# A change to a kernel

A Trainium2 kernel in raw Bass. Each change is traced through the code before it is run; then its result is given, and at the end why.

## The inputs

From the reference program:

~~~python
D_MODEL = 1024
BATCH = 1
SEQ = 1024
DEPTH = 1
D_MIX = D_MODEL
ATT_HEADS = 8
HEAD_DIM = 64
D_ATT = ATT_HEADS * HEAD_DIM
D_CONV = D_MIX - D_ATT
DILATED_PATTERNS = ((128, 1), (512, 4), (2048, 16))
ROPE_THETA = 500000.0
ROT_DIM = HEAD_DIM // 4
CONV_WIDTH = 31
N_MEM = 256
XATT_HEADS = 4
XATT_HEAD_DIM = D_MODEL // XATT_HEADS
D_FF = 4 * D_MODEL
D_IN = 3 * D_ATT + 2 * D_CONV
EPS = 1e-6
NEG_INF = -1e30
GRID_W = 64
N_ATT_HEADS = 8
ATT_HEAD_DIM = 64
D_ATT_2 = N_ATT_HEADS * ATT_HEAD_DIM
WIN_H_MAX = 8
WIN_W = 16
Q_BLOCK_W = 16
KV_BLOCK_W = Q_BLOCK_W + WIN_W
N_COL_BLOCKS = GRID_W // Q_BLOCK_W
D_REC = D_MODEL
N_REC_BLOCKS = 16
REC_BLOCK = D_REC // N_REC_BLOCKS
CONV_W = 4
LRU_C = 8.0
N_DIR = 2
D_FF_2 = 4 * D_MODEL
D_IN_2 = 3 * D_ATT_2 + 2 * D_REC + 2 * D_MODEL
SPLITS = [int(v) for v in np.cumsum([D_ATT_2, D_ATT_2, D_ATT_2, D_REC, D_REC, D_MODEL])]
_drawn_inputs = setup_inputs
def setup_inputs(seed=0):
    out = dict(first_inputs(seed))
    for name, value in second_inputs(seed + 1).items():
        if name != "x":
            out[name + "_2"] = value
    return out
def setup_inputs(seed=0):
    import zlib
    import numpy as np
    out = dict(_drawn_inputs(seed))
    spreads = {}
    factors = {'norm_mix_g': 4.801,
     'conv_ln_g': 3.589,
     'conv_ln_b': 3.203,
     'norm_x_g': 8.0,
     'norm_mem_g': 8.0,
     'norm_mlp_g': 7.876,
     'rpb_2': 56.895,
     'b_rg_a_2': 28.092,
     'b_rg_i_2': 8.0}
    for name, (base, spread) in spreads.items():
        noise = np.random.default_rng([zlib.crc32(name.encode()), seed]).standard_normal(out[name].shape)
        drawn = base * np.exp(spread * noise) if base else spread * noise
        out[name] = __import__('jax').numpy.asarray(drawn.astype(out[name].dtype))
    for name, factor in factors.items():
        out[name] = (out[name] * factor).astype(out[name].dtype)
    return out
~~~

## The kernel

This version passes the check below. Parts that the changes do not touch are left out, as marked.

~~~python
from contextlib import ExitStack, contextmanager
import numpy as np
import concourse.bass as bass
from concourse import mybir
F32 = mybir.dt.float32
F32R = mybir.dt.float32r
ALU = mybir.AluOpType
ACT = mybir.ActivationFunctionType
AX = mybir.AxisListType
P = 128
SEQ = 1024
D = 1024
KB = D // P
TT = SEQ // P
HALF = 512
HEADS = 8
DH = 64
D_ATT = HEADS * DH
D_CONV = D - D_ATT
CONV_BLOCKS = D_CONV // P
TAPS = 31
MID = (TAPS - 1) // 2
N_MEM = 256
X_HEADS = 4
X_DH = D // X_HEADS
# ... lines 26 to 29 left out
ROUNDS = {}
_at = 0
for _name, _n in (("glu", 4), ("qkv", 6), ("w_out", 4), ("xq", 4), ("xk", 4), ("xv", 4), ("xo", 4),
                  ("ff", 32), ("rec_in", 8), ("rec_out", 8), ("qkv2", 6), ("att_out", 8),
                  ("w_out2", 4), ("ff2", 32)):
    ROUNDS[_name] = _at
# ... lines 36 to 39 left out
for _name, _n in (("mix_g", KB), ("x_g", KB), ("mem_g", KB), ("mlp_g", KB), ("final_g", KB), ("ln1_g", KB), ("ln2_g", KB),
                  ("lnf_g", KB), ("conv_w", TAPS * CONV_BLOCKS), ("conv_b", 4), ("conv_ln_g", 4),
                  ("conv_ln_b", 4), ("b_in", 44), ("rec_conv_w", REC_TAPS * KB), ("rec_conv_b", KB),
                  ("b_rg_a", 16), ("b_rg_i", 16), ("lam", 16)):
    PARAMS[_name] = _at
    _at += _n
N_PARAMS = _at
B_Q, B_K, B_V, B_U, B_Y, B_GA, B_GR = 0, 4, 8, 12, 20, 28, 36
MASK_W = 2 * SEQ - P
# ... lines 49 to 54 stand in the diff
    def value(self):
        v = self.count
        for term in self.loops:
            v = term + v
        return v
    def __call__(self, instruction):
        instruction.then_inc(self.sem, 1)
        self.count += 1
        self.engine.wait_ge(self.sem, self.value())
def parts_before(tiles):
    before = [0]
    for st in range(16):
# ... lines 67 to 69 left out
def loop(engine, start, end, per_turn):
    before = {t: t.count for t in per_turn}
    with engine.Fori(start, end) as i:
        for t, n in per_turn.items():
            t.loops.append(i * n - start * n if start else i * n)
        yield i
        for t, n in per_turn.items():
            assert t.count - before[t] == n, (t.sem, "counts per turn:", t.count - before[t], "not", n)
            t.loops.pop()
    for t, n in per_turn.items():
        t.count = before[t] + n * (end - start)
def build(nc, io):
    with ExitStack() as ctx:
# ... lines 83 to 85 left out
        KIB4 = 4096
        def at(name, offset, shape, dtype=F32):
            return nc.alloc_sbuf_tensor_at(name, [P] + list(shape), dtype, offset=BASE + offset)
        o_a, o_b, o_h = 0, 65536, 131072
# ... lines 90 to 92 left out
        o_acc = o_rstd + KIB4
        o_t = o_acc + KIB4
        o_const = o_t + 3 * KIB4
        A_hi, A_lo = at("A_hi", o_a, [KB, SEQ], F32R), at("A_lo", o_a + 32768, [KB, SEQ], F32R)
        B_hi, B_lo = at("B_hi", o_b, [KB, SEQ], F32R), at("B_lo", o_b + 32768, [KB, SEQ], F32R)
        H = at("H", o_h, [KB, SEQ])
# ... lines 99 to 101 left out
        rstd = at("rstd", o_rstd, [SEQ])
        acc = at("acc", o_acc, [SEQ])
        T = [at(f"t{i}", o_t + i * KIB4, [SEQ]) for i in range(3)]
        par = at("par", o_const, [N_PARAMS])
        o = o_const + 4 * N_PARAMS + (-4 * N_PARAMS) % 32
        ident = at("ident", o, [P])
# ... lines 108 to 116 stand in the diff
        V, O = at("V", o_b + 32768, [TT, D_ATT]), at("O", o_b + 49152, [TT, D_ATT])
        U = at("U", o_h, [CONV_BLOCKS, SEQ])
# ... lines 119 to 127 stand in the diff
        XV = at("XV", o_a + 57344, [2, D])
        MSQ = at("MSQ", o_a + 49152, [KB, N_MEM])
        macc, mstd = at("macc", o_a + 57344, [N_MEM]), at("mstd", o_a + 58368, [N_MEM])
        MT = at("MT", o_t, [KB, N_MEM])
        XP = [at(f"XP{i}", o_t + 1024 * i, [N_MEM]) for i in range(2)]
        XPT = [at(f"XPT{i}", o_a + 32768 + 8192 * i, [2, SEQ]) for i in range(2)]
        RU, RC = T[1], at("RU", o_h, [SEQ])
        R_ = [at(f"R{i}", o_h + KIB4 * (1 + i), [SEQ]) for i in range(2)]
        I_ = [at(f"I{i}", o_h + KIB4 * (3 + i), [SEQ]) for i in range(2)]
        Z_ = [at(f"Z{i}", o_h + KIB4 * (5 + i), [SEQ]) for i in range(2)]
        WG = [at(f"WG{i}", o_h + KIB4 * 7 + 2048 * i, [4, P]) for i in range(2)]
        BE = [[at(f"BE{k}{i}", (o_t if k else o_h) + KIB4 * i, [16, GRID_W]) for i in range(2)] for k in range(2)]
# ... lines 140 to 143 left out
        QZ2 = [at(f"QZ2_{i}", o_h + 23552 + 512 * i, [P]) for i in range(2)]
        CM = at("CM", o_h + 24576, [GRID_W])
        RM = at("RM", o_h + 24832, [NB_ROWS, GRID_W])
        psum = ctx.enter_context(nc.psum_tensor("psum", [P, 8 * HALF], F32))
        PJ = [psum[:, 1024 * s:1024 * s + 1024] for s in range(2)]
        PX = psum[:, 2048:4096]
# ... lines 150 to 158 stand in the diff
                 "wg0 wg1 r_conv r_scan r_gates r_sig r_z r_sq r_root r_y r_out r_hi r_lo "
                 "g_sig mixed_out0 mixed_out1 mixed_in0 mixed_in1 att_sum split_hi split_lo x_back2 "
                 "b2_done v2_turned v2_copied bias_in0 bias_in1 masks2 "
                 "scores2 masked2 probs2 probs_t2 copied_t2 pv2 attended2 staged2 "
                 "o2_turned o2_hi o2_lo "
                 "y_ready y_out lam_exp lam_ready b2_free act_chain dve_chain pool_chain").split()
        S = {n: sem(n) for n in names}
# ... lines 166 to 172 left out
        def wait_job(eng, q, s):
            eng.wait_ge(S["products"], 2 * q + s + 1)
        def f32(t):
            return t.bitcast(F32)
        def wait_split(eng, q, s, kind):
            if kind == "memory":
                eng.wait_ge(S["memory_split"], 2 * q + (s + 1 - 2 * ROUNDS["xk"]))
# ... lines 180 to 224 left out
        def _(pool):
            chain, hi_split = Tally(pool, S["pool_chain"]), Tally(pool, S["hi_split"])
            pool.wait_ge(S["params"], 80)
            pool.memset(eps, EPS).then_inc(S["zeroed"], 1)
            def split(q, s, lo=True):
                pool.wait_ge(raw_in[s], 16 * q + 16)
                if not (isinstance(q, int) and q == 0):
                    pool.wait_ge(S["products"], 2 * q + s - 1)
                pool.tensor_tensor(small[:, 12:13], ident[:, 0:1], ident[:, 0:1], ALU.mult)
                hi = pool.tensor_scalar(w_hi[:, s], raw[:, s], 1.0, 1.0, ALU.mult, ALU.mult)
                if not lo:
                    hi_split(hi)
                    return
                chain(hi)
                pool.tensor_tensor(w_lo[:, s], raw[:, s], f32(w_hi[:, s]), ALU.subtract).then_inc(S["w_split"], 1)
            def splits(start, end):
                if start == 0:
                    split(0, 0)
                    split(0, 1)
                    start = 1
                with loop(pool, start, end, {chain: 2}) as q:
                    split(q, 0)
                    split(q, 1)
            def zero_stages(stages):
                for i in range(2):
                    chain(pool.memset(stages[i][:], 0.0))
            def stage_queries(stages, qt, staged, scores):
                with loop(pool, 0, 4, {chain: 0, staged: 16}) as m:
                    for t in range(TT):
                        for h in range(2):
                            st = 2 * t + h
                            if st >= 2:
                                pool.wait_ge(scores, 16 * m + (st - 1))
                            rows = slice(DH * h, DH * h + DH)
                            pool.tensor_tensor(small[rows, 12:13], ident[rows, 0:1], ident[rows, 0:1], ALU.mult)
                            src = qt[rows, bass.ds(m, 1), P * t:P * t + P].rearrange("p a b -> p (a b)")
# ... lines 261 to 271 stand in the diff
            splits(ROUNDS["xo"], ROUNDS["qkv2"] + 6)
            pool.wait_ge(S["r_lo"], KB)
            pool.wait_ge(S["b2_done"], 12)
            zero_stages(QZ2)
            stage_queries(QZ2, Q, Tally(pool, S["staged2"]), S["scores2"])
            splits(ROUNDS["att_out"], N_ROUNDS)
        @block.tensor
        def _(pe):
            split_by = ["early"]
            def job(q, s, x, kblocks=KB, order=None, ready=None, width=SEQ, turned=False):
# ... lines 282 to 286 left out
                if turned:
                    for r in range(width // P):
                        for k in order:
                            for i, (a, b) in enumerate(((hi, w_hi), (lo, w_hi), (hi, w_lo))):
                                last = pe.matmul(PJ[s][:, P * r:P * r + P], a[:, k, P * r:P * r + P], b[:, s, k, :],
                                                 start=(k == order[0] and i == 0), stop=(k == order[-1] and i == 2))
                    last.then_inc(S["products"], 1)
                    return
                step = min(width, HALF)
                for k in order:
                    if ready and ready[1][k] is not None:
                        pe.wait_ge(ready[0], ready[1][k])
                    for i, (w, b) in enumerate(((w_hi, hi), (w_hi, lo), (w_lo, hi))):
                        for c in range(0, width, step):
                            last = pe.matmul(PJ[s][:, c:c + step], w[:, s, k, :], b[:, k, c:c + step],
                                             start=(k == 0 and i == 0), stop=(k == kblocks - 1 and i == 2))
                if order[-1] == kblocks - 1:
                    last.then_inc(S["products"], 1)
# ... lines 305 to 316 left out
            def norm_stats(n):
                def run():
                    pe.wait_ge(S["norm_acc"], 8 * n + 8)
# ... lines 320 to 323 left out
                    for h in range(2):
                        last = pe.matmul(PX[:, HALF * h:HALF * h + HALF], ones_d[:], acc[:, HALF * h:HALF * h + HALF],
                                         start=True, stop=True)
                    last.then_inc(S["stats"], 1)
# ... lines 328 to 333 left out
            with pe.Fori(0, 2) as mm:
                def turn(i):
                    g = 6 * mm + i
                    pe.wait_ge(free[i % 2], 3 * mm + (ROUNDS["qkv"] + i // 2 + 1))
                    if i % 3 == 0:
                        if i == 3:
                            pe.wait_ge(S["v_copied"], 2 * mm + 1)
                        for t in range(TT):
                            last = pe.transpose(PX[:, P * t:P * t + P], T[i % 2][:, P * t:P * t + P], ident[:])
                    else:
                        r = {1: 0, 2: 1, 4: 2, 5: 3}[i]
                        if r:
                            pe.wait_ge(S["roped"], 4 * mm + r)
                        for h in range(2):
                            last = pe.matmul(PX[:, 1024 + HALF * h:1024 + HALF * h + HALF], rot[:],
                                             T[i % 2][:, HALF * h:HALF * h + HALF], start=True, stop=True)
                    last.then_inc(S["turned"], 1)
# ... lines 351 to 355 left out
                pe.wait_ge(S["v_copied"], 2 * mm + 2)
            def attention(kt, v, stages, probs_buf, pt_buf, first, tiles, sems):
                staged, scores, masked, probs, probs_t, copied_t, pv, attended = (S[n] for n in sems)
                pb = parts_before(tiles)
                def head_pair(m, more=True):
                    def score(st, m=m):
                        t, h = st // 2, st % 2
                        pe.wait_ge(staged, 16 * m + (st + 1))
                        if st >= 2:
                            pe.wait_ge(masked, 16 * m + (st - 1))
                        w = P * tiles[t]
                        for c in range(0, w, HALF):
                            n = min(HALF, w - c)
                            keys = kt[:, bass.ds(m, 1), P * first[t] + c:P * first[t] + c + n].rearrange("p a b -> p (a b)")
                            last = pe.matmul(PJ[h][:, c:c + n], stages[h][:], keys, start=True, stop=True)
                        last.then_inc(scores, 1)
                    def turn(st):
                        t, h = st // 2, st % 2
                        pe.wait_ge(probs, 16 * m + (st + 1))
                        for part in range((tiles[t] + 3) // 4):
                            for k in range(4 * part, min(4 * part + 4, tiles[t])):
                                last = pe.transpose(PX[:, P * k:P * k + P], probs_buf[h][:, P * k:P * k + P], ident[:])
                            last.then_inc(probs_t, 1)
                    def values(st):
                        t, h = st // 2, st % 2
                        pe.wait_ge(copied_t, pb[16] * m + pb[st + 1])
                        if st >= 2:
                            pe.wait_ge(attended, 16 * m + (st - 1))
                        for k in range(tiles[t]):
                            vals = v[:, first[t] + k, bass.ds(2 * DH * m + DH * h, DH)]
                            last = pe.matmul(PX[:, 1024 + HALF * h:1024 + HALF * h + DH], pt_buf[h][:, k, :], vals,
                                             start=(k == 0), stop=(k == tiles[t] - 1))
                        last.then_inc(pv, 1)
                    if isinstance(m, int) and m == 0:
                        score(0)
                    for st in range(16):
                        if st < 15:
                            score(st + 1)
                        elif more:
                            pe.wait_ge(masked, 16 * m + 15)
                            score(0, m + 1)
                        if st:
                            values(st - 1)
                        turn(st)
                    values(15)
                    pe.wait_ge(masked, 16 * m + 16)
                head_pair(0)
                with pe.Fori(1, 3) as m:
# ... lines 404 to 412 stand in the diff
                                 start=True, stop=True)
            last.then_inc(S["ln_mean"], 1)
            def turn_output(done, lo_done):
                for m in range(4):
                    if m >= 2:
                        pe.wait_ge(lo_done, m - 1)
# ... lines 419 to 431 stand in the diff
            for s in range(2):
                job(q0, s, A, order=[4, 5, 6, 7], ready=(S["ln_lo"], [None] * 4 + [1, 2, 3, 4]))
            with pe.Fori(q0 + 1, q0 + 4) as q:
                job(q, 0, A)
                job(q, 1, A)
            q0 = ROUNDS["xq"]
# ... lines 438 to 442 left out
            pe.matmul(PX[:, 1024:1024 + N_MEM], ones_d[:], macc[:], start=True, stop=True).then_inc(S["m_stat"], 1)
# ... lines 444 to 449 left out
            rounds("xk", 4, (MH, ML), width=N_MEM)
# ... lines 451 to 455 left out
            def x_score(i):
# ... lines 457 to 459 left out
                for k in range(2):
                    last = pe.matmul(PJ[i % 2][:, 0:N_MEM], XQ[:, 2 * h + k, P * t:P * t + P], XKT[:, 2 * h + k, :],
                                     start=(k == 0), stop=(k == 1))
                last.then_inc(S["x_scores"], 1)
            def x_turn(i):
# ... lines 465 to 467 left out
                for k in range(2):
                    last = pe.transpose(PX[:, HALF * (i % 2) + P * k:HALF * (i % 2) + P * k + P],
                                        XP[i % 2][:, P * k:P * k + P], ident[:])
                last.then_inc(S["x_turned"], 1)
            def x_values(g, f):
# ... lines 473 to 476 left out
                for k in range(2):
                    last = pe.matmul(PX[:, 1024 + HALF * f:1024 + HALF * f + HALF],
                                     XV[:, k, X_DH * h + P * f:X_DH * h + P * f + P], XPT[h % 2][:, k, c:c + HALF],
                                     start=(k == 0), stop=(k == 1))
                last.then_inc(S["x_pv"], 1)
# ... lines 482 to 506 left out
            def rec_round(m, slot, first=False):
# ... lines 508 to 514 left out
                for d in range(2):
                    for g in range(2):
                        if d or not first:
                            pe.wait_ge(S["r_sig"], 4 * m + (2 * d + g - 1))
                        for h in range(2):
                            last = pe.matmul(PX[:, 1024 * g + HALF * h:1024 * g + HALF * h + HALF],
                                             WG[slot][:, 2 * d + g, :], RU[:, HALF * h:HALF * h + HALF],
                                             start=True, stop=True)
                        last.then_inc(S["r_gates"], 1)
# ... lines 524 to 535 left out
            with pe.Fori(0, 2) as mm:
                def turn_v(i):
                    pe.wait_ge(S["b2_done"], 6 * mm + (i + 1))
                    if i == 3:
                        pe.wait_ge(S["v2_copied"], 2 * mm + 1)
                    for t in range(TT):
                        last = pe.transpose(PX[:, P * t:P * t + P], T[2][:, P * t:P * t + P], ident[:])
                    last.then_inc(S["v2_turned"], 1)
# ... lines 544 to 549 left out
            attention(K, V, QZ2, P2, PT2, NB_FIRST, NB_TILES,
                      ("staged2", "scores2", "masked2", "probs2", "probs_t2", "copied_t2", "pv2", "attended2"))
            turn_output(S["o2_turned"], S["o2_lo"])
# ... lines 553 to 560 left out
            rounds("w_out2", 4, A, ready=(S["split_lo"], [k + 1 for k in range(KB)]))
            mlp("ff2", B, A, 4, 1)
            norm_stats(5)()
        @block.scalar
        def _(act):
            chain = Tally(act, S["act_chain"])
# ... lines 567 to 573 stand in the diff
                act.wait_ge(free[s], q + 1)
            def norm_block(n, m, gain, hi=None):
                if hi is not None:
                    scale = ln1_gain[:, bass.ds(m, 1)] if gain == "ln1_g" else pcol(gain, m)
                    tallies["norm_hi"](act.activation(block_of(hi, m), block_of(H, m), ACT.Copy, scale=scale))
                if not (isinstance(m, int) and n == 0 and m == 0):
                    act.wait_ge(S["norm_acc"], m + 8 * n)
                take_waits()
                if n == 3:
                    tallies["sq2"](act.activation(T[0][:], block_of(H, m), ACT.Square, scale=pcol("final_g", m)))
                    take_waits()
                tallies["norm_sq"](act.activation(T[2][:], block_of(H, m), ACT.Square))
            def norm_std(n):
                act.wait_ge(S["stats"], n + 1)
                tallies["std"](act.activation(rstd[:], PX[:, 0:SEQ], ACT.Sqrt, bias=eps))
            act.wait_ge(S["params"], 80)
            act.wait_ge(S["zeroed"], 1)
            lam = par[:, PARAMS["lam"]:PARAMS["lam"] + 16]
            tallies["lam_exp"](act.activation(T[0][:, 0:16], lam, ACT.Abs))
            tallies["lam_exp"](act.activation(T[0][:, 0:16], T[0][:, 0:16], ACT.Exp, scale=-1.0))
# ... lines 594 to 598 left out
            act.wait_ge(S["norm_acc"], 8)
            act.wait_ge(S["norm_lo"], 8)
# ... lines 601 to 605 left out
            def store_conv(tile, n):
                act.wait_ge(S["conv_done"], n)
                tallies["conv_stored"](act.activation(block_of(U, tile), cacc[:], ACT.Copy))
            with loop(act, 0, 2, {tallies["v_copied"]: 2, tallies["conv_stored"]: 1}) as mm:
                for i in range(2):
                    act.wait_ge(S["turned"], 6 * mm + (3 * i + 1))
                    dst = V[:, :, bass.ds(2 * P * mm + P * i, P)]
                    tallies["v_copied"](act.activation(dst, PX[:, 0:SEQ].rearrange("p (t c) -> p t c", c=P), ACT.Copy))
                store_conv(mm, mm + 1)
            act.wait_ge(S["roped"], 8)
            act.dma_start(MK[:], io["dilated_mask"]).then_inc(S["mask_in"], 16)
            def soft_step(m, st, tiles, scale, probs_buf, pt_buf, sems):
                t, h = st // 2, st % 2
                masked, probs_t, pv = (S[n] for n in sems[:3])
                probs, copied_t = tallies[sems[3]], tallies[sems[4]]
                w = P * tiles[t]
                act.wait_ge(masked, 16 * m + (st + 1))
                probs(act.activation(probs_buf[h][:, 0:w], probs_buf[h][:, 0:w], ACT.Exp, bias=nmx[:, h:h + 1],
                                     scale=scale, accum_out=rsum[:, h:h + 1]))
                if st >= 2:
                    act.wait_ge(pv, 16 * m + (st - 1))
                pb = parts_before(tiles)
                for part in range((tiles[t] + 3) // 4):
# ... lines 629 to 648 stand in the diff
                act.wait_ge(S["ln_scaled"], c + 1)
                if c >= 2:
                    act.wait_ge(S["ln_lo"], c - 1)
                t = T[1 + c % 2]
                tallies["ln_act"](act.activation(t[:], U[:, c, :], ACT.Silu, scale=pcol("conv_ln_g", c), bias=pcol("conv_ln_b", c)))
                tallies["ln_hi"](act.activation(A_hi[:, 4 + c, :], t[:], ACT.Copy))
            act.dma_start(H[:], io["x"]).then_inc(S["x_back"], 16)
            q0 = ROUNDS["w_out"]
            act.wait_ge(S["ln_lo"], 4)
            act.dma_start(MT[:].rearrange("p a b -> p (a b)"), io["mem"]).then_inc(S["mem_in"], 16)
            per = {tallies["norm_hi"]: 2, tallies["norm_sq"]: 2}
            with loop(act, 0, 4, per) as i:
# ... lines 661 to 671 left out
            with act.Fori(0, 4) as i:
                for s in range(2):
                    wait_job(act, i + ROUNDS["xk"], s)
                    act.activation(block_of(XKT, 2 * i + s), PJ[s][:, 0:N_MEM], ACT.Copy).then_inc(free[s], 1)
            with act.Fori(0, 4) as i:
                for s in range(2):
                    wait_job(act, i + ROUNDS["xv"], s)
                    act.activation(XV[:, :, bass.ds(2 * P * i + P * s, P)],
                                   PJ[s][:, 0:N_MEM].rearrange("p (r c) -> p r c", c=P), ACT.Copy).then_inc(free[s], 1)
            def x_exp(i):
                act.wait_ge(S["x_max"], i + 1)
                tallies["x_exp"](act.activation(XP[i % 2][:], PJ[i % 2][:, 0:N_MEM], ACT.Exp, bias=nmx[:, i % 2:i % 2 + 1],
                                                scale=X_DH ** -0.5, accum_out=rsum[:, i % 2:i % 2 + 1]))
# ... lines 685 to 731 left out
            act.wait_ge(S["norm_acc"], 32)
            act.wait_ge(S["norm_lo"], 32)
# ... lines 734 to 774 left out
            def gate(bias_block, q, m):
# ... lines 776 to 785 left out
            act.activation(small[:, 9:10], small[:, 8:9], ACT.Copy).then_inc(S["b2_free"], 1)
# ... lines 787 to 794 left out
            with loop(act, 0, 2, {tallies["b2_done"]: 6, tallies["v2_copied"]: 2}) as mm:
                for i in range(6):
# ... lines 797 to 800 left out
                    elif kind == 1:
                        tallies["b2_done"](act.activation(block_of(Q, m), T[i % 2][:], ACT.Identity,
                                                          bias=small[:, bass.ds(m + 72, 1)], scale=DH ** -0.5))
                    else:
                        tallies["b2_done"](act.activation(block_of(K, m), T[i % 2][:], ACT.Identity, bias=pcol("b_in", m + B_K)))
                        act.wait_ge(S["v2_turned"], 2 * mm + (i // 3 + 1))
# ... lines 807 to 820 left out
            with loop(act, 0, 4, {tallies["g_sig"]: 2}) as i:
                for s in range(2):
                    m = 2 * i + s
                    fetch(m, s)
                    gate(B_GA, m + ROUNDS["att_out"], m)
                    act.wait_ge(S["att_sum"], m + 1)
            for k in range(KB):
                tallies["split_hi"](act.activation(A_hi[:, k, :], H[:, k, :], ACT.Copy))
# ... lines 829 to 832 left out
            with loop(act, 0, 4, {tallies["norm_hi"]: 2, tallies["norm_sq"]: 2}) as i:
                for s in range(2):
                    evacuated(i + ROUNDS["w_out2"], s)
                    norm_block(4, 2 * i + s, "ln2_g", B_hi)
            mlp("ff2", (A_hi, A_lo), 4, None, None, 1)
            norm_std(5)
# ... lines 839 to 845 stand in the diff
            def take(q, s, out, in1, op=ALU.mult):
                wait_job(dve, q, s)
                dve.tensor_tensor(out, PJ[s], in1, op).then_inc(free[s], 1)
            def norm_block(n, m, gain, hi=None, lo=None):
                if lo is not None:
                    scale = ln1_gain[:, bass.ds(m, 1)] if gain == "ln1_g" else pcol(gain, m)
                    dve.wait_ge(S["norm_hi"], m + (8 * n + 1))
                    tl["norm_lo"](dve.scalar_tensor_tensor(block_of(lo, m), block_of(H, m), scale,
                                                           f32(block_of(hi, m)), ALU.mult, ALU.subtract))
                if n == 3:
                    dve.wait_ge(S["sq2"], m + 1)
                    chain(dve.tensor_tensor(T[1][:], T[1][:], T[0][:], ALU.add))
                dve.wait_ge(S["norm_sq"], m + (8 * n + 1))
                tl["norm_acc"](dve.tensor_tensor(acc[:], acc[:], T[2][:], ALU.add))
            def norm_std(n):
                dve.wait_ge(S["std"], n + 1)
                chain(dve.reciprocal(rstd[:], rstd[:]))
            def tap(tile, order):
                j = ([MID] + [j for j in range(TAPS) if j != MID])[order]
                w = par[:, bass.ds(tile + (PARAMS["conv_w"] + CONV_BLOCKS * j), 1)]
                u = lambda a, b: U[:, bass.ds(tile, 1), a:b].rearrange("p a b -> p (a b)")
                sh = j - MID
                if order == 0:
                    chain(dve.tensor_scalar(cacc[:], u(0, SEQ), w, pcol("conv_b", tile), ALU.mult, ALU.add))
                    return
                a, b = max(0, -sh), min(SEQ, SEQ - sh)
                done = tl["conv_done"] if order == TAPS - 1 else chain
                done(dve.scalar_tensor_tensor(cacc[:, a:b], u(a + sh, b + sh), w, cacc[:, a:b], ALU.mult, ALU.add))
# ... lines 874 to 900 left out
            with loop(dve, 0, 4, {chain: 1}) as i:
                q = i + ROUNDS["glu"]
                take(q, 0, T[0][:], rstd[:])
                dve.wait_ge(S["gate"], i + 1)
# ... lines 905 to 908 left out
            with loop(dve, 0, 2, {chain: 30 + 8, tl["roped"]: 4, tl["conv_done"]: 1}) as mm:
                def finish(i):
                    dve.wait_ge(S["turned"], 6 * mm + (i + 1))
# ... lines 912 to 915 left out
                        tl["roped"](dve.tensor_tensor(out, t[:], T[2][:], ALU.add))
# ... lines 917 to 926 left out
                dve.wait_ge(S["conv_stored"], mm + 1)
            def soft_steps(m, first_tiles, tiles, scale, probs_buf, mask, sems, between=None):
                scores, probs_t, pv = (S[n] for n in sems[:3])
                masked, attended = tl[sems[3]], tl[sems[4]]
                pb = parts_before(tiles)
                def out(st):
                    t, h = st // 2, st % 2
                    dve.wait_ge(pv, 16 * m + (st + 1))
                    chain(dve.reciprocal(rinv[:, h:h + 1], rsum[:, h:h + 1]))
                    attended(dve.tensor_scalar(O[:, t, bass.ds(2 * DH * m + DH * h, DH)],
                                               PX[:, 1024 + HALF * h:1024 + HALF * h + DH], rinv[:, h:h + 1], None, ALU.mult))
                for st in range(16):
                    t, h = st // 2, st % 2
                    w = P * tiles[t]
                    dve.wait_ge(scores, 16 * m + (st + 1))
                    if st >= 2:
                        dve.wait_ge(probs_t, pb[16] * m + pb[st - 1])
                    dve.memset(small[:, 11:12], 0.0)
                    chain(dve.tensor_tensor_reduce(probs_buf[h][:, 0:w], PJ[h][:, 0:w], mask(t, h), 1.0, -3e38,
                                                   ALU.add, ALU.max, accum_out=mx[:, h:h + 1]))
                    masked(dve.tensor_scalar(nmx[:, h:h + 1], mx[:, h:h + 1], -scale, None, ALU.mult))
                    if between:
                        between(st)
                    if st:
# ... lines 951 to 965 stand in the diff
            dve.wait_ge(S["ln_mean"], 1)
            for c in range(CONV_BLOCKS):
                tl["ln_centred"](dve.tensor_tensor(U[:, c, :], U[:, c, :], PX[:, 0:SEQ], ALU.subtract))
            dve.wait_ge(S["ln_sq"], 2)
            tl["ln_added"](dve.tensor_tensor(T[0][:], T[1][:], T[2][:], ALU.add))
# ... lines 971 to 979 stand in the diff
                tl["ln_scaled"](dve.tensor_tensor(U[:, c, :], U[:, c, :], acc[:], ALU.mult))
            for c in range(CONV_BLOCKS):
                dve.wait_ge(S["ln_hi"], c + 1)
                tl["ln_lo"](dve.tensor_tensor(A_lo[:, 4 + c, :], T[1 + c % 2][:], f32(A_hi[:, 4 + c, :]), ALU.subtract))
            def residual(name_or_q, n, gain, hi, lo, between_norm=False):
                q0 = ROUNDS[name_or_q] if isinstance(name_or_q, str) else name_or_q
                per = {tl["norm_acc"]: 2}
                if lo is not None:
                    per[tl["norm_lo"]] = 2
# ... lines 989 to 994 left out
                with loop(dve, 0, 4, per) as i:
                    for s in range(2):
                        if between_norm:
                            h = block_of(H, 2 * i + s)
                            chain(dve.scalar_tensor_tensor(h, h, pcol("final_g", 2 * i + s), T[1][:], ALU.mult, ALU.mult))
                        take(i + q0, s, block_of(H, 2 * i + s), block_of(H, 2 * i + s), ALU.add)
                        norm_block(n, 2 * i + s, gain, hi, lo)
            dve.wait_ge(S["x_back"], 16)
# ... lines 1003 to 1020 left out
            def memory_lo(q, s):
                dve.wait_ge(S["hi_split"], 2 * q + (s + 1 - 2 * ROUNDS["xk"]))
                dve.tensor_tensor(w_lo[:, s], raw[:, s], f32(w_hi[:, s]), ALU.subtract).then_inc(S["memory_split"], 1)
# ... lines 1024 to 1054 left out
            def mlp(name, u, n, gain, hi, lo, layer):
                q0 = ROUNDS[name]
                norm_std(n)
                def up(c):
                    with loop(dve, 0, 4, {tl["u_lo"]: 2}) as i:
                        for s in range(2):
                            m = 2 * i + s
                            wait_job(dve, 8 * c + i + q0, s)
                            dve.scalar_tensor_tensor(T[s][:], PJ[s], 0.0, rstd[:], ALU.max, ALU.mult).then_inc(free[s], 1)
# ... lines 1064 to 1142 left out
            with dve.Fori(0, 2) as mm:
                for i in range(6):
                    if i >= 2:
                        dve.wait_ge(S["b2_done"], 6 * mm + (i - 1))
                    take(3 * mm + (ROUNDS["qkv2"] + i // 2), i % 2, T[i % 2][:], rstd[:])
                dve.wait_ge(S["b2_done"], 6 * mm + 6)
# ... lines 1149 to 1152 left out
            for m in range(4):
# ... lines 1154 to 1158 left out
                def between(st, m=m):
                    if m < 3 and st in (4, 6, 8, 10):
                        i = st // 2 - 2
                        dve.wait_ge(S[f"bias_in{(m + 1) % 2}"], 32 * ((m + 1) // 2) + 32)
                        bias_parts(m + 1, i % 2)[i // 2]()
# ... lines 1164 to 1188 left out
def dilated_mask():
# ... lines 1190 to 1193 left out
    scale = DH ** 0.5
    return np.where(count > 0, scale * np.log(np.maximum(count, 1)), -1e30 * scale).astype(np.float32)
def rotary_tables():
    half = 8
# ... lines 1198 to 1208 left out
def window_masks():
# ... lines 1210 to 1215 left out
    rows = np.where((d >= -4) & (d <= 3), 0.0, -1e30).astype(np.float32)
# ... lines 1217 to 1232 left out
        paired(w1[16:20], w1[12:16]), qkv(w1), tiles_of(two("w_out")), tiles_of(two("w_xq")), tiles_of(two("w_xk")),
# ... lines 1234 to 1274 left out
~~~

## The check

Each version is built for the chip and then run in the instruction-level simulator with its race detector on. The run must end, and the outputs must be finite and agree with the reference within bounds. A version can fail by a data race, a semaphore race, a deadlock, NaN or inf, wrong values, a read of memory that it has not written, or a refusal by the build. The simulator fills memory that was never written with NaN and refuses most reads of bytes that still belong to an earlier tile.

## Change 1, to the kernel above

~~~diff
--- before.py
+++ after.py
@@ -49,6 +49,7 @@
 NB_FIRST = [0, 0, 0, 1, 2, 3, 4, 4]
 NB_TILES = [4, 4, 5, 5, 5, 5, 4, 4]
 NB_ROWS = 10
+PAIRS = 4 * TT
 class Tally:
     def __init__(self, engine, sem):
         self.engine, self.sem, self.count, self.loops = engine, sem, 0, []
@@ -108,9 +109,12 @@
         ones_d = at("ones_d", o + 512, [P])
         ones_c = at("ones_c", o + 1024, [P])
         rot = at("rot", o + 1536, [P])
-        small = at("small", o + 2048, [76])
+        small = at("small", o + 2048, [100])
         mx, nmx, rsum, rinv = (small[:, 2 * i:2 * i + 2] for i in range(4))
         eps = small[:, 8:9]
+        lowest = [[small[:, 76 + 2 * i + h:77 + 2 * i + h] for i in range(3)] for h in range(2)]
+        sums = [small[:, 82 + 2 * i:84 + 2 * i] for i in range(3)]
+        rsums = [small[:, 88 + 2 * i:90 + 2 * i] for i in range(3)]
         ln1_gain = small[:, 64:72]
         lru_c, lru_e, lru_s = small[:, 16:32], small[:, 32:48], small[:, 48:64]
         Q, K = at("Q", o_b, [4, SEQ]), at("K", o_b + 16384, [4, SEQ])
@@ -119,9 +123,9 @@
         cosT, sinT = at("cosT", o_h + 16384, [SEQ]), at("sinT", o_h + 20480, [SEQ])
         cacc = at("cacc", o_h + 28672, [SEQ])
         MK = at("MK", o_h + 16384, [MASK_W])
-        P1 = [at(f"P1_{i}", o_a + i * KIB4, [SEQ]) for i in range(2)]
-        PT1 = [at(f"PT1_{i}", o_a + (2 + i) * KIB4, [TT, P]) for i in range(2)]
-        QZ1 = [at(f"QZ1_{i}", o_a + 32768 + 512 * i, [P]) for i in range(2)]
+        P1 = [[at(f"P1_{h}{i}", (o_b + 49152 + (2 * i + h) * KIB4) if i < 2 else (o_a + 49152 + h * KIB4), [SEQ])
+               for i in range(3)] for h in range(2)]
+        PT1 = [[at(f"PT1_{h}{i}", o_a + 16384 + (2 * i + h) * KIB4, [TT, P]) for i in range(2)] for h in range(2)]
         XQ = at("XQ", o_a, [KB, SEQ])
         MH, ML = at("MH", o_a + 32768, [KB, N_MEM], F32R), at("ML", o_a + 40960, [KB, N_MEM], F32R)
         XKT = at("XKT", o_a + 49152, [KB, N_MEM])
@@ -150,9 +154,9 @@
         names = ("params raw0 raw1 w_split hi_split memory_split products free0 free1 x_in0 x_in1 x_in2 x_in3 "
                  "norm_hi norm_sq norm_lo norm_acc stats std sq2 mean2 std1 "
                  "gate turned roped v_copied conv_done conv_stored mask_in "
-                 "staged scores masked probs probs_t copied_t pv attended zeroed "
+                 "scores masked exped inverted probs probs_t copied_t pv o_hi attended zeroed "
                  "ln_sum ln_mean ln_centred ln_sq ln_added ln_var ln_std ln_scaled ln_act ln_hi ln_lo "
-                 "o_turned o_hi o_lo x_back "
+                 "x_back "
                  "mem_in m_sq m_acc m_stat m_std m_norm m_hi m_lo "
                  "x_scores x_max x_exp x_probs x_turned x_copied x_pv x_hi x_lo "
                  "u_hi u_sq u_lo spilled std_out std_in "
@@ -261,11 +265,15 @@
                             staged(pool.tensor_copy(stages[h][rows, :], src))
                     pool.wait_ge(scores, 16 * m + 16)
             splits(0, ROUNDS["w_out"])
-            pool.wait_ge(S["products"], 2 * ROUNDS["w_out"])
-            zero_stages(QZ1)
-            pool.wait_ge(S["roped"], 8)
-            stage_queries(QZ1, Q, Tally(pool, S["staged"]), S["scores"])
-            splits(ROUNDS["w_out"], ROUNDS["xk"])
+            split(ROUNDS["w_out"], 0)
+            split(ROUNDS["w_out"], 1)
+            for p in range(PAIRS):
+                pool.wait_ge(S["inverted"], p + 1)
+                for h in range(2):
+                    probs = P1[h][p % 3]
+                    pool.tensor_scalar(probs[:], probs[:], rsums[p % 3][:, h:h + 1], 1.0,
+                                       ALU.mult, ALU.mult).then_inc(S["probs"], 1)
+            splits(ROUNDS["w_out"] + 1, ROUNDS["xk"])
             with loop(pool, ROUNDS["xk"], ROUNDS["xo"], {hi_split: 2}) as q:
                 split(q, 0, lo=False)
                 split(q, 1, lo=False)
@@ -404,9 +412,50 @@
                     head_pair(m)
                 head_pair(3, more=False)
                 pe.wait_ge(attended, 64)
+            def pair_scores(p):
+                m, t = p // TT, p % TT
+                if p:
+                    pe.wait_ge(S["masked"], 2 * p)
+                for c in range(0, SEQ, HALF):
+                    for h in range(2):
+                        rows = slice(DH * h, DH * h + DH)
+                        last = pe.matmul(PJ[h][:, c:c + HALF], Q[rows, m, P * t:P * t + P], K[rows, m, c:c + HALF],
+                                         start=True, stop=True)
+                last.then_inc(S["scores"], 1)
+            def pair_turn(p, part):
+                h, n = part // 2, 4 * p + part
+                pe.wait_ge(S["probs"], 2 * p + h + 1)
+                if n >= 2:
+                    pe.wait_ge(S["copied_t"], n - 1)
+                for k in range(4):
+                    key = P * (4 * (part % 2) + k)
+                    last = pe.transpose(PX[:, HALF * (part % 2) + P * k:HALF * (part % 2) + P * k + P],
+                                        P1[h][p % 3][:, key:key + P], ident[:])
+                last.then_inc(S["probs_t"], 1)
+            def pair_values(p, half):
+                m, t = p // TT, p % TT
+                if half == 0:
+                    pe.wait_ge(S["copied_t"], 4 * p + 4)
+                    if m and t % 4 == 0:
+                        pe.wait_ge(S["attended"], 2 * m - 1 + t // 4)
+                for k in range(4 * half, 4 * half + 4):
+                    for h in range(2):
+                        last = pe.matmul(PX[DH * h:DH * h + DH, 1024 + P * t:1024 + P * t + P],
+                                         V[:, k, 2 * DH * m + DH * h:2 * DH * m + DH * h + DH], PT1[h][p % 2][:, k, :],
+                                         start=(k == 0), stop=(k == TT - 1))
+                if half:
+                    last.then_inc(S["pv"], 1)
             pe.wait_ge(S["roped"], 8)
-            attention(K, V, QZ1, P1, PT1, [0] * TT, [TT] * TT,
-                      ("staged", "scores", "masked", "probs", "probs_t", "copied_t", "pv", "attended"))
+            pair_scores(0)
+            for i in range(PAIRS + 2):
+                if i + 1 < PAIRS:
+                    pair_scores(i + 1)
+                for half in range(2):
+                    if 1 <= i <= PAIRS:
+                        pair_turn(i - 1, 2 * half)
+                        pair_turn(i - 1, 2 * half + 1)
+                    if i >= 2:
+                        pair_values(i - 2, half)
             pe.wait_ge(S["ln_sum"], 1)
             for h in range(2):
                 last = pe.matmul(PX[:, HALF * h:HALF * h + HALF], ones_c[:], T[0][:, HALF * h:HALF * h + HALF],
@@ -419,13 +468,12 @@
                     for t in range(TT):
                         last = pe.transpose(PJ[m % 2][:, P * t:P * t + P], O[:, t, P * m:P * m + P], ident[:])
                     last.then_inc(done, 1)
-            turn_output(S["o_turned"], S["o_lo"])
+            pe.wait_ge(S["attended"], 8)
             pe.wait_ge(S["ln_added"], 3)
             for h in range(2):
                 last = pe.matmul(PX[:, 1024 + HALF * h:1024 + HALF * h + HALF], ones_c[:],
                                  T[0][:, HALF * h:HALF * h + HALF], start=True, stop=True)
             last.then_inc(S["ln_var"], 1)
-            pe.wait_ge(S["o_lo"], 4)
             q0 = ROUNDS["w_out"]
             for s in range(2):
                 job(q0, s, A, order=[0, 1, 2, 3])
@@ -567,7 +615,7 @@
             def take_waits():
                 act.activation(small[:, 10:11], small[:, 8:9], ACT.Copy)
             tallies = {n: Tally(act, S[n]) for n in (
-                "norm_hi norm_sq std sq2 std1 gate v_copied conv_stored probs copied_t ln_sq ln_std ln_act ln_hi o_hi "
+                "norm_hi norm_sq std sq2 std1 gate v_copied conv_stored exped copied_t ln_sq ln_std ln_act ln_hi o_hi "
                 "m_sq m_std m_hi x_exp x_copied x_hi u_hi u_sq r_sig r_z r_root r_y r_hi "
                 "lam_exp g_sig split_hi v2_copied probs2 copied_t2 o2_hi b2_done").split()}
             def evacuated(q, s):
@@ -629,20 +677,42 @@
                     act.wait_ge(probs_t, pb[16] * m + (pb[st] + part + 1))
                     a, b = 4 * part, min(4 * part + 4, tiles[t])
                     copied_t(act.activation(pt_buf[h][:, a:b, :].rearrange("p a b -> p (a b)"), PX[:, P * a:P * b], ACT.Copy))
-            with loop(act, 0, 2, {tallies["probs"]: 32, tallies["copied_t"]: 64, tallies["conv_stored"]: 1}) as mm:
-                for sub in range(2):
-                    for st in range(16):
-                        soft_step(2 * mm + sub, st, [TT] * TT, DH ** -0.5, P1, PT1,
-                                  ("masked", "probs_t", "pv", "probs", "copied_t"))
-                store_conv(mm + 2, mm + 3)
+            def pair_exp(p, h):
+                act.wait_ge(S["masked"], 2 * p + h + 1)
+                probs = P1[h][p % 3]
+                act.activation(probs[:], probs[:], ACT.Exp, bias=lowest[h][p % 3], scale=-1.0,
+                               accum_out=sums[p % 3][:, h:h + 1]).then_inc(S["exped"], 1)
+            def pair_copy(p, part):
+                h = part // 2
+                if p >= 2:
+                    act.wait_ge(S["pv"], p - 1)
+                act.wait_ge(S["probs_t"], 4 * p + part + 1)
+                a = 4 * (part % 2)
+                act.activation(PT1[h][p % 2][:, a:a + 4, :].rearrange("p a b -> p (a b)"),
+                               PX[:, P * a:P * a + HALF], ACT.Copy).then_inc(S["copied_t"], 1)
+            def pair_out_hi(m, half):
+                act.wait_ge(S["pv"], TT * m + 4 * half + 4)
+                act.activation(A_hi[:, m, HALF * half:HALF * half + HALF],
+                               PX[:, 1024 + HALF * half:1024 + HALF * half + HALF], ACT.Copy).then_inc(S["o_hi"], 1)
+            pair_exp(0, 0)
+            pair_exp(0, 1)
+            for i in range(PAIRS + 3):
+                if i >= 3 and (i - 3) % 4 == 3:
+                    pair_out_hi((i - 3) // TT, (i - 3) % TT // 4)
+                for h in range(2):
+                    if 1 <= i <= PAIRS:
+                        pair_copy(i - 1, 2 * h)
+                        pair_copy(i - 1, 2 * h + 1)
+                    if i + 1 < PAIRS:
+                        pair_exp(i + 1, h)
+                if i == 15:
+                    store_conv(2, 3)
+            store_conv(3, 4)
             for c in range(CONV_BLOCKS):
                 act.wait_ge(S["ln_centred"], c + 1)
                 if c >= 2:
                     act.wait_ge(S["ln_added"], 1)
                 tallies["ln_sq"](act.activation(T[1 + c % 2][:], U[:, c, :], ACT.Square))
-            for m in range(4):
-                act.wait_ge(S["o_turned"], m + 1)
-                tallies["o_hi"](act.activation(A_hi[:, m, :], PJ[m % 2], ACT.Copy))
             act.wait_ge(S["ln_var"], 1)
             tallies["ln_std"](act.activation(acc[:], PX[:, 1024:2048], ACT.Sqrt, bias=eps))
             for c in range(CONV_BLOCKS):
@@ -839,7 +909,7 @@
         @block.vector
         def _(dve):
             chain = Tally(dve, S["dve_chain"])
-            ones = ("norm_lo norm_acc roped conv_done masked attended ln_sum ln_centred ln_added ln_scaled ln_lo o_lo "
+            ones = ("norm_lo norm_acc roped conv_done masked attended ln_sum ln_centred ln_added ln_scaled ln_lo "
                     "mean2 m_acc m_norm m_lo x_max x_probs x_lo u_lo r_conv r_scan r_sq r_out r_lo att_sum split_lo "
                     "masked2 attended2 o2_lo y_ready lam_ready").split()
             tl = {n: Tally(dve, S[n]) for n in ones}
@@ -951,15 +1021,38 @@
                         out(st - 1)
                 out(15)
             dve.wait_ge(S["mask_in"], 48)
-            with loop(dve, 0, 2, {chain: 64 + 30, tl["masked"]: 32, tl["attended"]: 32, tl["conv_done"]: 1}) as mm:
-                for sub in range(2):
-                    def between(st, sub=sub):
-                        if 16 * sub + st < TAPS:
-                            tap(mm + 2, 16 * sub + st)
-                    soft_steps(2 * mm + sub, [0] * TT, [TT] * TT, DH ** -0.5, P1,
-                               lambda t, h: MK[:, SEQ - P - P * t:2 * SEQ - P - P * t],
-                               ("scores", "probs_t", "pv", "masked", "attended"), between)
-                dve.wait_ge(S["conv_stored"], mm + 3)
+            def pair_mask(p, h):
+                t = p % TT
+                if p >= 3:
+                    dve.wait_ge(S["probs_t"], 4 * (p - 3) + 2 * h + 2)
+                dve.wait_ge(S["scores"], p + 1)
+                dve.tensor_tensor_reduce(P1[h][p % 3][:], PJ[h], MK[:, SEQ - P - P * t:2 * SEQ - P - P * t],
+                                         -DH ** -0.5, 3e38, ALU.add, ALU.min,
+                                         accum_out=lowest[h][p % 3]).then_inc(S["masked"], 1)
+            def pair_invert(p):
+                dve.wait_ge(S["exped"], 2 * p + 2)
+                dve.reciprocal(rsums[p % 3], sums[p % 3]).then_inc(S["inverted"], 1)
+            def pair_out_lo(m, half):
+                part = slice(HALF * half, HALF * half + HALF)
+                dve.wait_ge(S["o_hi"], 2 * m + half + 1)
+                dve.tensor_tensor(A_lo[:, m, part], PX[:, 1024 + HALF * half:1024 + HALF * half + HALF],
+                                  f32(A_hi[:, m, part]), ALU.subtract).then_inc(S["attended"], 1)
+            pair_mask(0, 0)
+            pair_mask(0, 1)
+            for i in range(PAIRS + 3):
+                if i < PAIRS:
+                    pair_invert(i)
+                if i + 1 < PAIRS:
+                    pair_mask(i + 1, 0)
+                    pair_mask(i + 1, 1)
+                if i >= 3 and (i - 3) % 4 == 3:
+                    pair_out_lo((i - 3) // TT, (i - 3) % TT // 4)
+                for j in (2 * i, 2 * i + 1):
+                    if j == TAPS + 1:
+                        dve.wait_ge(S["conv_stored"], 3)
+                    if j != TAPS and j <= 2 * TAPS:
+                        tap(2 + j // (TAPS + 1), j % (TAPS + 1))
+            dve.wait_ge(S["conv_stored"], 4)
             chain(dve.tensor_tensor(T[0][:], U[:, 0, :], U[:, 1, :], ALU.add))
             chain(dve.tensor_tensor(T[0][:], T[0][:], U[:, 2, :], ALU.add))
             tl["ln_sum"](dve.tensor_tensor(T[0][:], T[0][:], U[:, 3, :], ALU.add))
@@ -971,9 +1064,6 @@
             for c in (2, 3):
                 dve.wait_ge(S["ln_sq"], c + 1)
                 tl["ln_added"](dve.tensor_tensor(T[0][:], T[0][:], T[1 + c % 2][:], ALU.add))
-            for m in range(4):
-                dve.wait_ge(S["o_hi"], m + 1)
-                tl["o_lo"](dve.tensor_tensor(A_lo[:, m, :], PJ[m % 2], f32(A_hi[:, m, :]), ALU.subtract))
             dve.wait_ge(S["ln_std"], 1)
             chain(dve.reciprocal(acc[:], acc[:]))
             for c in range(CONV_BLOCKS):
~~~

### Trace

1. Hunks in order.
- `PAIRS = 4 * TT` is 32.
- `small` grows from 76 to 100 columns: `lowest` 76–81, `sums` 82–87, `rsums` 88–93.
- `P1` becomes 2 heads × 3 slots, `PT1` 2 × 2; `QZ1` goes.
- Semaphores: `staged`, `o_turned`, `o_lo` go; `exped`, `inverted` arrive.
- Pool: splits round `w_out` early, then scales 64 probability tiles.
- PE: `pair_scores` (PJ, banks 0–3), `pair_turn` (banks 4, 5), `pair_values` (banks 6, 7); `attended` 8 replaces the output turn.
- ACT: `pair_exp`, `pair_copy`, `pair_out_hi`, with `store_conv` unrolled.
- DVE: `pair_mask`, `pair_invert`, `pair_out_lo`, with taps unrolled.

2. Space and aliasing. `small` gains 96 bytes; `BASE` and some offsets are left out, so the total cannot be formed. Columns 72–75 hold the Q bias (`m + 72`), so 76 onward is new. P1 slots 0 and 1 take o_b+49152..65536, which is O, unused in this phase now. Slot 2 takes o_a+49152..57344, A_lo blocks 4 and 5. PT1 takes o_a+16384..32768, A_hi blocks 4–7. `pair_out_hi` writes A_hi blocks 0–3 (0..16384) and `pair_out_lo` A_lo blocks 0–3 (32768..49152). Nothing live overlaps inside the phase.

3. Do earlier A readers finish? The qkv products precede the scores on PE, and the skill says matmuls complete in order. DVE's first P1 write waits `scores` 1, and ACT's first writes come later still. At the far end, A_hi[4+c] overwrites PT1 after ACT's last `pair_out_hi`, which waits `pv` 32. A_lo[4+c] overwrites P1 slot 2 after DVE waited `o_hi` 8, which implies `pv` 32. Both ends are ordered.

4. Score arithmetic. Does the negative scale suit the exponential? `tensor_tensor_reduce(..., -DH ** -0.5, 3e38, ALU.add, ALU.min` keeps the passing call's shape, where the sum is formed and then scaled. P1 becomes -(s+mask)/8 and `lowest` its minimum. ACT computes exp(-P1 + lowest) = exp((s+mask-max)/8). Mask entries of -8e30 become +1e30 and give exp 0. Seed 3e38 is above every value. DVE has one PSUM input, which is legal.

5. PE score operands. `Q[rows, m, ...]` and `K[rows, ...]` contract 64 partitions at row 0 or 64, replacing zero-padded queries. Can two row tiles share a bank? In order: h0 bank 0, h1 bank 2, h0 bank 1, h1 bank 3. They never meet in one bank. PJ reuse: `wait_ge(S["masked"], 2 * p)` covers both masks of pair p-1. For p=0 the qkv turns waited both `free` counts.

6. P1 slots. mask(3) reuses slot 0 and waits `probs_t` 2h+2, so both transposes of that head of pair 0 are done; those waited `probs` after Pool, after `inverted`, after `exped`. For p=31 the wait is 4·28+2h+2, the same form. `sums[p%3]`: ACT exp(p) waits mask(p), which sits on DVE after invert(p-3). `rsums[p%3]`: invert(p) follows mask(p), whose `probs_t` wait implies Pool's read of p-3. `lowest`: exp(p-3) was awaited by invert(p-3). Three slots suffice everywhere.

7. Transposes and copies. Part n=4p+part goes to bank 4+n%2 and waits `copied_t` n-1, so copy n-2 has finished. ACT copies `PX[:, P * a:P * a + HALF]` with a 0 or 4, the same bank. PT1 slot p%2: copy(p) waits `pv` p-1, so values(p-2) are done. `pair_values` waits `copied_t` 4p+4. No engine meets another in a bank here.

8. Values and accumulation bits. V (128 keys × 64) stationary, PT1 moving, giving [64, 128] at partitions 64h. Heads interleave in one bank with starts at k=0. Would h1's start clear h0's bits? The skill makes the zero region bank × written quadrants: h0 holds quadrants 0–1, h1 2–3, so they are independent. A later t clears finished columns' bits only, not their data. Transposes between halves go to banks 4 and 5. Different column tiles may share a bank.

9. Banks 6 and 7 against ACT and DVE. `pair_out_hi(m,0)` waits `pv` 8m+4 and reads bank 6 while PE fills bank 7. DVE waits `o_hi` 2m+half+1 before reading the same half. PE's next write to bank 6 (m+1, t=0) waits `attended` 2(m+1)-1, to bank 7 `attended` 2(m+1). For m=1 these are 1 and 2: exactly halves 0 and 1 of m=0. Feature rows 64h in block m equal the old transposed O.

10. Deadlock by turn i. PE: scores(i+1), turns(i-1), values(i-2). ACT: copies(i-1) interleaved with exp(i+1). DVE: invert(i), mask(i+1). At i=2: scores(3) needs mask(2), from DVE turn 1; turn(1,0) needs `probs` 3, from Pool after invert(1), which needs exp(1), ACT turn 0. ACT then copies (1,0),(1,1), and exp(3,0) needs mask(3), which needs turns of pair 0, done in PE turn 1. Turn(1,2) needs `copied_t` 5, already issued ahead of exp(3,0). At i=18, values(16) needs `attended` 3: that is m=1 half 0, DVE turn 14. At the end, PE stops at i=33 with values(31), ACT and DVE at i=34 with out(3,1). No cycle appears.

11. Taps. j=30 at i=15 raises `conv_done` to 3; ACT stores at its i=15 after exp(16), which needs only mask(16), before that tap. DVE at i=16 waits `conv_stored` 3 after invert(16) and mask(17), which need nothing behind the store. j=31 is skipped, j=62 ends at i=31, `conv_done` 4, and both waits match. Tile indices are 2 and 3.

12. Pool. `split(10, s)` waits `products` 19 and 20, which qkv ends at; the loop from 11 waits 21 after the pairs. `chain` advances by Tally. `tensor_scalar` uses only SBUF, one pointer scalar and an immediate, and each core's own partitions. The dropped DVE `memset(small[:, 11:12])` has no printed reader.

13. Removed waits. `o_lo` 4 guarded both PJ and A_lo; `attended` 8 covers both, as DVE's last out follows mask(31). `ln_mean` into banks 4 and 5 follows `ln_sum`, after `conv_stored` 4, after all ACT copies. `ln_var` into banks 6 and 7 follows `attended` 8. `turn_output` remains with the o2 names. Unseen lines could name a removed semaphore; none printed does.

14. Weighing. The riskiest access is the interleaved two-head accumulation in banks 6 and 7, closed by the quadrant split and the `attended` waits. The residual doubt is the unformed SBUF total. The forecast is that the version will pass.

Verdict before the run: it passes the check (chance of passing: 83 in 100).

### Result

The version passed the check. It also gave the right result on a Trainium2 chip.

## Why change 1 passed

A near version deadlocked:

~~~text
DeadlockException: Deadlock detected!
simulate(): machine quiescent with 36 timeline(s) still parked — deadlock:
  core 0 I-12906: parked on SemWait { wait: SyncWait { sync_type: semaphore, id: 127, ant_name: Some("conv_stored"), wait_mode: sem_ge_imm, wait_value: Some(3), wait_reg: None }, receive_overhead_ns: 7 }
  core 0 I-15598: parked on SemWait { wait: SyncWait { sync_type: semaphore, id: 103, ant_name: Some("w_split"), wait_mode: sem_ge_reg, wait_value: None, wait_reg: Some("SP_tmp_148") }, receive_overhead_ns: 0 }
[cut]
~~~

From that version to this one:

~~~diff
--- before.py
+++ after.py
@@ -706,5 +706,5 @@
                     if i + 1 < PAIRS:
                         pair_exp(i + 1, h)
-                if i == 18:
+                if i == 15:
                     store_conv(2, 3)
             store_conv(3, 4)
@@ -1049,8 +1049,8 @@
                     pair_out_lo((i - 3) // TT, (i - 3) % TT // 4)
                 for j in (2 * i, 2 * i + 1):
-                    if j == TAPS:
+                    if j == TAPS + 1:
                         dve.wait_ge(S["conv_stored"], 3)
-                    if j < 2 * TAPS:
-                        tap(2 + j // TAPS, j % TAPS)
+                    if j != TAPS and j <= 2 * TAPS:
+                        tap(2 + j // (TAPS + 1), j % (TAPS + 1))
             dve.wait_ge(S["conv_stored"], 4)
             chain(dve.tensor_tensor(T[0][:], U[:, 0, :], U[:, 1, :], ALU.add))
~~~

The place most easily broken is the unrolled hand-off of `cacc` between ACT and DVE. DVE computes the third conv tile beside the attention pairs, ACT stores it, and DVE may overwrite `cacc` only after `conv_stored` 3.

In the near version DVE waits at `j == TAPS`, so j = 31, in turn 15, after `mask(16)`. ACT stores only at `i == 18`. Before that, in turn 16, ACT meets `pair_exp(17, h)`, which waits `masked` for pair 17. DVE writes that mask in its turn 16, behind the wait. The cycle is closed; the message names the parked wait on `conv_stored`, value 3. The parked `w_split` wait is likely a consequence.

Here `if i == 15:` puts the store after `pair_exp(16, h)`, which needs only DVE's turn 15. Tap j = 30 in that turn raises `conv_done` to 3. DVE's wait now stands at j = 32, in turn 16, after `mask(17)`. By recount, the early store is what breaks the cycle: moving only the DVE wait would leave ACT stuck at `pair_exp(18, h)` in turn 17 (not run). The later wait adds slack. The rule comes from the code: each engine's program issues its waits in order.

The trace in hindsight. The forecast was right. Step 11 decided it: it placed j = 30 at turn 15, the store after `exp(16)`, and DVE's wait after `mask(17)`. The recount agrees, j = 62 falling at turn 31. Step 10 followed the other waits, and its values hold, for example `attended` 3 before pair 16's values, from DVE turn 14. 

The pass settles step 2's open SBUF total: the build accepted it. Step 13's "none printed does" and step 5's PJ guard for pair 0 rest partly on left-out lines; the build, the simulator's race check and the right result on the chip bear them out for this run.

To carry over. When a looped hand-off between two engines is unrolled into a software pipeline, find for each wait the turn of its increment on the other engine, and check that everything ahead of that increment needs only work issued before the wait.
